# A change to a kernel

A Trainium2 kernel in raw Bass. Each change is traced through the code before it is run; then its result is given, and at the end why.

## The inputs

From the reference program:

~~~python
D_MODEL = 1024
BATCH = 1
SEQ = 256
DEPTH = 1
N_META = 16
BLOCK = 128
PAD_FRONT = BLOCK - N_META
N_HEADS = 8
QK_NOPE = 64
QK_ROPE = 32
V_DIM = 64
Q_LORA = 256
KV_LORA = 128
ROPE_THETA = 10000.0
ATTN_SCALE = (QK_NOPE + QK_ROPE) ** -0.5
ATTN_WIDTH = N_HEADS * V_DIM
CONV_DIM = 512
CONV_GROUPS = 8
CONV_W = 3
MIX_WIDTH = ATTN_WIDTH + CONV_DIM
IN_COLS = Q_LORA + KV_LORA + QK_ROPE + 3 * CONV_DIM
SPLITS = [Q_LORA, Q_LORA + KV_LORA, Q_LORA + KV_LORA + QK_ROPE,
          Q_LORA + KV_LORA + QK_ROPE + CONV_DIM, Q_LORA + KV_LORA + QK_ROPE + 2 * CONV_DIM]
N_GROUPS = 4
EXPERTS_PER_GROUP = 8
N_EXPERTS = N_GROUPS * EXPERTS_PER_GROUP
TOP_K = 2
D_FF = 256
EPS = 1e-6
NEG_INF = -1e30
LRU_WIDTH = D_MODEL
LRU_BLOCKS = 16
LRU_BLOCK_W = LRU_WIDTH // LRU_BLOCKS
LRU_C = 8.0
CONV_W_2 = 4
ATT_HEADS = 16
ATT_HEAD_DIM = 64
ATT_WIDTH = ATT_HEADS * ATT_HEAD_DIM
Q_BLOCK = 128
D_FF_2 = 4 * D_MODEL
PLE_DIM = 256
NORM_EPS = 1e-6
IN_WIDTH = sum(IN_SPLITS)
def setup_inputs(seed=0):
    out = dict(first_inputs(seed))
    for name, value in second_inputs(seed + 1).items():
        if name != "x":
            out[name + "_2"] = value
    return out
def setup_inputs(seed=0):
    import zlib
    import numpy as np
    out = dict(_drawn_inputs(seed))
    spreads = {}
    factors = {'b_group_router': 4.257,
     'b_expert_router': 2.755,
     'norm_mix_g_2': 7.537,
     'conv_b_2': 3.743,
     'b_rgate_2': 31.076,
     'b_igate_2': 23.48,
     'norm_mlp_g_2': 16.132,
     'norm_ple_g_2': 200.0,
     'norm_final_g_2': 22.251,
     'p_2': 8.426,
     'w_ple_gate_2': 18.304,
     'w_ple_2': 8.485}
    for name, (base, spread) in spreads.items():
        noise = np.random.default_rng([zlib.crc32(name.encode()), seed]).standard_normal(out[name].shape)
        drawn = base * np.exp(spread * noise) if base else spread * noise
        out[name] = __import__('jax').numpy.asarray(drawn.astype(out[name].dtype))
    for name, factor in factors.items():
        out[name] = (out[name] * factor).astype(out[name].dtype)
    return out
~~~

## The kernel

This version passes the check below. Parts that the changes do not touch are left out, as marked.

~~~python
import math
from contextlib import ExitStack
import numpy as np
import concourse.bass as bass
from concourse import mybir
F32 = mybir.dt.float32
F32R = mybir.dt.float32r
BF16 = mybir.dt.bfloat16
I32 = mybir.dt.int32
U32 = mybir.dt.uint32
ALU = mybir.AluOpType
ACT = mybir.ActivationFunctionType
AX = mybir.AxisListType
P = 128
D = 1024
DC = D // P
S = 256
META = 16
T = S + META
TT = S // P
EPS = 1e-6
HEADS, NOPE, ROPE, VD = 8, 64, 32, 64
QD = NOPE + ROPE
Q_LORA, KV_LORA, CONV = 256, 128, 512
ATTN = HEADS * VD
# ... lines 26 to 38 left out
SLAB = 2048
RING = 12
RING2 = 8
NB = 4
# ... lines 43 to 51 left out
FIRST1 = {name: min(u for u, (i, _, _) in enumerate(UNITS1) if i == s) for s, (name, _) in enumerate(SLABS1)}
WOVEN = FIRST1["xin0"]
# ... lines 54 to 69 left out
U_V, U_GLRU, U_GATT, U_BRL, U_BRA, U_OUT, U_P, U_MLP, U_PLE = 32, 40, 48, 56, 64, 72, 80, 82, 146
# ... lines 71 to 74 left out
def offsets(table):
    at, out = 0, {}
# ... lines 77 to 83 left out
SQ_AT, _ = offsets(NORMS)
NORM_NO = {name: i for i, (name, _) in enumerate(NORMS)}
NCH = dict(NORMS)
SPLITS = [("cq", 2), ("ckv", 1), ("shared", 2), ("y_lru", 8), ("p2", 2), ("y_att", 8)]
SP_AT, _ = offsets(SPLITS)
NSP = dict(SPLITS)
IN_PLACE = ("y_lru", "y_att")
VALUE_AT, _ = offsets([(name, 0 if name in IN_PLACE else n) for name, n in SPLITS])
def build(nc, A, out):
    ctx = ExitStack()
    with ctx:
# ... lines 95 to 106 left out
        def mark(name):
            engine = next(e for e, names in MARKS.items() if name in names)
            return ev(f"{engine}_mark"), MARKS[engine].index(name) + 1
# ... lines 110 to 115 left out
        def ev(name):
            if name not in made:
                made[name] = ctx.enter_context(nc.semaphore(name))
            return made[name]
# ... lines 120 to 125 left out
        HH = sb("HH", [P, 2, S], F32R)
        HL = sb("HL", [P, 2, S], F32R)
# ... lines 128 to 131 left out
        cos_t = sb("cos_t", [P, T])
        sin_t = sb("sin_t", [P, T])
        ident = sb("ident", [P, P])
        ones = sb("ones", [P, P])
        before = sb("before", [P, P])
        swap = sb("swap", [QD, QD])
# ... lines 138 to 154 left out
        warm = sb("warm", [1, 5])
        small_lru = sb("small_lru", [P, 5 * DC])
        overflow = sb("overflow", [1, 1], I32)
        ps = ctx.enter_context(nc.psum_tensor("ps", [P, 8, 512], F32))
# ... lines 159 to 168 left out
        kpe = ar(0, T)
        cq = ar(272, 2 * T).rearrange("p (c t) -> p c t", c=2)
# ... lines 171 to 173 left out
        vtok = hT[:].rearrange("p c t -> p (c t)")[:, 0:3 * ATTN].rearrange("p (k n) -> p k n", k=3)
        qcat = ar(3200, HEADS * S).rearrange("p (h t) -> p h t", h=HEADS)
        kcat = ar(5248, HEADS * T).rearrange("p (h t) -> p h t", h=HEADS)
        prob = ar(7424, 2 * T).rearrange("p (b t) -> p b t", b=2)
        def probT(b):
            t = (ar(7968, 3 * P), XT[:].rearrange("p b t -> p (b t)")[:, 0:3 * P])[b]
            return t.rearrange("p (k t) -> p k t", k=3)
        rope_a = ar(272, 2 * S)
        sq1 = lambda k: ar(2176 + T * k, T)
        mix_sq = lambda k: (ar(S * k, S) if k < 4 else (std, rstd, cos_t, sin_t)[k - 4][:, 0:S])
        mixed_scaled = lambda t: (ar(0, D), ar(7424, D))[t]
        mix_std, mix_root = stat[:, 24:28], stat[:, 28:32]
# ... lines 186 to 190 left out
        h1 = ar(2048, TT * D).rearrange("p (k d) -> p k d", k=TT)
# ... lines 192 to 211 left out
        def att_buf(i):
            g = (0, 4, 7)[i // 4]
            at = Z0 + g * SLAB + (i % 4) * 512
# ... lines 215 to 219 left out
        def cum(b):
            at = Z0 + 6 * SLAB + b * 2 * (S + 1)
            return big[:, at:at + 2 * (S + 1)].rearrange("p (h k) -> p h k", h=2)
        def att(b):
            at = (Z0 + 6 * SLAB + 4 * (S + 1), Z0 + 7 * SLAB + 512)[b]
            return big[:, at:at + 2 * S].rearrange("p (h k) -> p h k", h=2)
        def p_tok(t):
            at = Z0 + 7 * SLAB + 1536 + t * 256
            return big[:, at:at + 256]
# ... lines 229 to 234 left out
        mix_hi = [sel_part(0), sel_part(1), xh2[:, 6, :], xh2[:, 7, :], HH[:, 0, :], HH[:, 1, :], xh2[:, 2, :], xh2[:, 3, :]]
        mix_lo = [sel_part(2), sel_part(3), xl2[:, 6, :], xl2[:, 7, :], HL[:, 0, :], HL[:, 1, :], xl2[:, 2, :], xl2[:, 3, :]]
        mix_in = lambda k: yc[:, k, :] if k < 4 else ps[:, (k - 4) // 2, (k % 2) * S:(k % 2 + 1) * S]
        mix_gain = lambda k: g1("conv_out_norm", k) if k < 4 else g1("attn_out_norm", k - 4)
        def in_mix(k):
            return (0, 4, 5, 1, 2, 3, 6, 7).index(k) + 1
        by_row = lambda a: a.rearrange("p (c q) -> p q c", c=DC)
        in_order = lambda a: a.rearrange("p (q c) -> p q c", c=DC)
# ... lines 243 to 248 stand in the diff
            if name == "kv":
                v = s[:, 0:8 * 160].rearrange("p (c n) -> p c n", c=DC)
                o = buf.rearrange("p (c n) -> p c n", c=DC)
                if j == 0:
                    return v[:, :, 0:P], o
                rep = v[:, :, P:P + ROPE].unsqueeze(2).to_broadcast([P, DC, 4, ROPE])
                return rep, buf.rearrange("p (c r n) -> p c r n", c=DC, r=4)
            if name == "uq":
                v = s[:, 0:2 * 768].rearrange("p (c n) -> p c n", c=2)
                return v[:, :, j * QD:(j + 1) * QD], buf[:, 0:2 * QD].rearrange("p (c n) -> p c n", c=2)
            if name == "ukv":
                v = s[:, 0:D].rearrange("p (h two n) -> p two h n", h=HEADS, two=2)
                return v, buf.rearrange("p (two h n) -> p two h n", h=HEADS, two=2)
# ... lines 262 to 284 left out
        def taken1(u_no):
            names = [UNITS1[k][1] for k in range(u_no + 1) if UNITS1[k][1] not in UNCOUNTED]
            mine = names[-1] in BY_VECTOR
            n = sum((x in BY_VECTOR) == mine for x in names)
            return ev("unit_taken_by_vector" if mine else "unit_taken_by_scalar"), n
# ... lines 290 to 318 left out
        def expert_slabs(queue, parity):
            for q in range(QUADS):
                for s in range(parity, RING, 2):
                    if q == 0:
                        last = max(i for i in range(N1) if (i + SHIFT1) % RING == s)
                        queue.wait_ge(ev("unit_split"), LAST1[last] + 1)
# ... lines 325 to 496 left out
        def _(act):
            s = nc.scalar
            act.dma_start(pos_int[0:1, :], A["positions"]).then_inc(ev("pos_loaded"), 16)
            def high1(u_no):
                if u_no >= U1:
                    return
                if u_no >= NB:
                    act.wait_ge(ev("unit_used"), u_no - NB + 1)
                act.wait_ge(*slab1(UNITS1[u_no][0]))
                src, dst = pack1(u_no, WH[:, u_no % NB, :])
                s.activation(dst, src, ACT.Copy).then_inc(ev("unit_high"), 1)
            def high2(v):
                if v >= U2:
                    return
                act.wait_ge(ev("unit_used"), U1 + v - NB + 1)
                act.wait_ge(*slab2(UNITS2[v][0]))
                src, dst = pack2(v, WH[:, v % NB, :])
                s.activation(dst, src, ACT.Copy).then_inc(ev("unit_high"), 1)
            def take1(u_no, dst, func=ACT.Copy, rows=P, n=T, scale=1.0):
                act.wait_ge(ev("unit_used"), u_no + 1)
                s.activation(dst, ps[0:rows, bank1(u_no), 0:n], func, scale=scale).then_inc(ev("unit_taken_by_scalar"), 1)
# ... lines 518 to 521 left out
            def root_of_mean(name, n):
# ... lines 523 to 525 left out
                s.activation(std[:, 0:n], ps[:, 7, 0:n], ACT.Sqrt, scale=1.0 / (NCH[name] * P), bias=EPS)\
                    .then_inc(ev("std_ready"), 1)
            def high_in_place(src, c, units):
                act.wait_ge(ev("unit_used"), U1 + units)
                s.activation(xh2[:, c, :], src[:, c, :], ACT.Copy).then_inc(ev("split_high"), 1)
            def highs(name, dsts, n, wait=None):
                if wait:
                    act.wait_ge(*wait)
                for c, dst in enumerate(dsts):
                    k = SP_AT[name] + c
                    act.wait_ge(ev("split_value"), VALUE_AT[name] + c + 1)
                    s.activation(dst, XT[:, k % 2, 0:n], ACT.Copy).then_inc(ev("split_high"), 1)
            act.wait_ge(*const("ones"))
            square_root_ahead(0)
            for t in range(TT):
# ... lines 541 to 543 left out
                s.activation(xs(1, t), xs(0, t), ACT.Sqrt, scale=1.0 / D, bias=EPS).then_inc(ev("x_std"), 1)
                if t == 0:
                    act.wait_ge(*mark("meta_square"))
# ... lines 547 to 554 left out
            for k in range(1, NB - 1):
                high1(k)
            for k, dst in enumerate((cq[:, 0, :], cq[:, 1, :], ckv, kpe)):
                high1(k + 3)
                if k < 3:
                    act.wait_ge(ev("unit_used"), k + 1)
                    if k < 2:
                        square("cq", k, ps[:, bank1(k), META:T], S)
# ... lines 563 to 565 left out
                if k == 2:
                    root_of_mean("cq", S)
            highs("cq", [HH[:, c, :] for c in range(2)], S)
            def rope_table(j):
                act.wait_ge(ev("angle_reduced"), j + 1)
                s.activation((sin_t, cos_t)[j][NOPE:QD, :], (ang_k, ang)[j][NOPE:QD, :], ACT.Sin)\
                    .then_inc(ev("rope_table"), 1)
            for k in range(4):
                high1(k + 7)
                take1(FIRST1["gc0"] + k, u[:, k, :])
                if k == 0:
                    root_of_mean("ckv", T)
# ... lines 578 to 604 stand in the diff
                    act.wait_ge(ev("prob_turned"), n - 1)
                s.activation(prob[:, b, 0:keys], ps[:, 4 + b, 0:keys], ACT.Exp, scale=-1.0,
                             bias=small[:, 6 + b:7 + b], accum_out=small[:, 8 + b:9 + b]).then_inc(ev("exp_done"), 1)
            def mix_high(k):
                if k < 4:
                    act.wait_ge(ev("unit_taken_by_vector"), 4 + k + 1)
                    if k >= 2:
                        act.wait_ge(ev("unit_used"), WOVEN + 8)
                else:
# ... lines 614 to 626 stand in the diff
                s.activation(probT(b)[0:META, 2, :], ps[0:META, 6 + b, 3 * P:4 * P], ACT.Copy)\
                    .then_inc(ev("probT_ready"), 1)
                if n + 2 < HEADS * TT:
                    exps(n + 2)
                if n % 2 == 0:
                    high1(WOVEN + 3 + n // 2)
                if n in (9, 11, 13, 15):
                    mix_high((n - 9) // 2)
                if n == 10:
                    mix_high(4)
                    mix_high(5)
            high1(WOVEN + 11)
            mix_high(6)
            mix_high(7)
            square_root_ahead(3)
            u0 = FIRST1["or0"]
# ... lines 643 to 656 stand in the diff
                act.wait_ge(ev("mixed"), t + 1)
                s.activation(junk, h1[:, t, :], ACT.Square, accum_out=st(0, t)).then_inc(ev("tok_square"), 1)
                act.wait_ge(ev("tok_square"), t + 1)
                s.activation(st(1, t), st(0, t), ACT.Sqrt, scale=1.0 / D, bias=EPS).then_inc(ev("tok_std"), 1)
                if t == 0:
                    for k in range(3):
                        high1(u0 + 4 + k)
            for t in range(TT):
                act.wait_ge(ev("h_mixed"), t + 1)
                s.activation(junk, h1[:, t, :], ACT.Square, accum_out=st(3, t)).then_inc(ev("tok_square"), 1)
                act.wait_ge(ev("tok_square"), 1 * TT + t + 1)
                s.activation(st(4, t), st(3, t), ACT.Sqrt, scale=1.0 / D, bias=EPS).then_inc(ev("tok_std"), 1)
            of_chunk = lambda c: ps[:, 4 + c % 4, (c // 4) * S:(c // 4 + 1) * S]
            act.wait_ge(ev("unit_used"), FIRST1["or1"] + 2)
# ... lines 671 to 675 left out
            for c in range(DC):
                turned(0, c)
                s.activation(xh2[:, c, :], of_chunk(c), ACT.Copy, scale=g1("pre_ffn_norm", c))\
                    .then_inc(ev("turned_high"), 1)
            act.wait_ge(*mark("ffn_in_root"))
# ... lines 681 to 683 left out
            u0 = FIRST1["shg"]
            high1(u0 + 3)
            high1(u0 + 4)
            act.wait_ge(ev("unit_used"), u0 + 2)
            for t in range(TT):
                s.activation(sact[:, t, :], ps[:, 1 + t, 0:FF], ACT.Silu, scale=st(5, t)).then_inc(ev("sh_gate"), 1)
            high1(u0 + 5)
            def gathered(n, o, c, bank):
                act.wait_ge(ev("gathered"), n + 1)
                for k in range(2):
                    s.activation(xg[:, o % 2, c + k, :], ps[:, bank, k * 2 * SLOTS:(k + 1) * 2 * SLOTS], ACT.Copy,
                                 scale=gain_pc[:, c + k:c + k + 1]).then_inc(ev("xg_by_scalar"), 1)
            act.wait_ge(ev("gain_pc_loaded"), 16)
            def gathered_first(half):
                act.wait_ge(ev("gathered"), 2 * half + 1)
                for c in range(4):
                    s.activation(xg[:, 0, c, half * SLOTS:(half + 1) * SLOTS],
                                 ps[:, (5, 7)[half], c * SLOTS:(c + 1) * SLOTS], ACT.Copy,
                                 scale=gain_pc[:, c:c + 1]).then_inc(ev("xg_by_scalar"), 1)
            gathered_first(0)
            gathered_first(1)
            act.wait_ge(*mark("group_centred"))
            s.activation(r_ge, r_g4, ACT.Exp).then_inc(ev("scalar_mark"), 1)
            act.wait_ge(*mark("pair_diff"))
            s.activation(r_s(5), r_s(4), ACT.Exp).then_inc(ev("scalar_mark"), 1)
# ... lines 709 to 711 left out
            def rows_of(q):
# ... lines 713 to 715 left out
                s.activation(yrow[:, 0:512], ps[:, 2, :], ACT.Copy).then_inc(ev("rows_by_scalar"), 1)
# ... lines 717 to 725 left out
            for q in range(1, QUADS):
# ... lines 727 to 733 left out
                if q == 4:
                    act.wait_ge(*mark("lambda_abs"))
# ... lines 736 to 808 left out
            def sigmoids(n):
                keys = (n % TT + 1) * P
# ... lines 811 to 828 left out
            for n in range(HEADS2):
# ... lines 830 to 833 left out
                keys = (n % TT + 1) * P
# ... lines 835 to 857 left out
            def turned_rows(no, t):
                for k in range(2):
                    act.wait_ge(ev("rows_turned"), 4 * no + 2 * t + k + 1)
                    bank = (4 if no == 0 else 0) + 2 * t + k
# ... lines 862 to 915 left out
        def _(dve):
            v = nc.vector
            steps = [0]
            def chain(ins):
                steps[0] += 1
                ins.then_inc(ev("vector_step"), 1)
                dve.wait_ge(ev("vector_step"), steps[0])
            def low1(u_no):
                if u_no >= U1:
                    return
                dve.wait_ge(ev("unit_high"), u_no + 1)
                src, h = pack1(u_no, WH[:, u_no % NB, :])
                _, dst = pack1(u_no, WL[:, u_no % NB, :])
                v.tensor_tensor(dst, src, h.bitcast(F32), ALU.subtract).then_inc(ev("unit_split"), 1)
# ... lines 930 to 935 left out
                v.tensor_tensor(dst, src, h.bitcast(F32), ALU.subtract).then_inc(ev("unit_split"), 1)
# ... lines 937 to 956 left out
            def low_in_place(name, src, c):
                dve.wait_ge(ev("split_high"), SP_AT[name] + c + 1)
# ... lines 959 to 967 left out
            v.tensor_tensor_reduce(meta_junk[0:META, :], x_tok[0:META, 2, :], x_tok[0:META, 2, :], 1.0, 0.0, ALU.mult,
                                   ALU.add, xs(0, 2)[0:META, :]).then_inc(ev("vector_mark"), 1)
            dve.wait_ge(ev("pos_loaded"), 16)
            v.tensor_scalar(pos_row[0:1, META:T], pos_int[0:1, :], float(META), None, ALU.add)\
                .then_inc(ev("vector_mark"), 1)
# ... lines 973 to 975 left out
            dve.wait_ge(*mark("meta_std"))
# ... lines 977 to 997 left out
            rows = slice(NOPE, QD)
            angp = ps[rows, 6, 0:T]
            kr_a = rope_a[rows, 0:T]
            def reduce_angle(k):
# ... lines 1002 to 1008 left out
                for part in (p2, p3):
                    chain(v.scalar_tensor_tensor(out=dst[rows, :], in0=tmp, scalar=-part, in1=dst[rows, :],
                                                 op0=ALU.mult, op1=ALU.add))
                chain(v.tensor_scalar(dst[rows, :], dst[rows, :], turn * two_pi, lim, ALU.add, ALU.min))
                v.tensor_scalar(dst[rows, :], dst[rows, :], -lim, None, ALU.max).then_inc(ev("angle_reduced"), 1)
            for k in range(1, 5):
                low1(k)
            dve.wait_ge(*mark("angles"))
            reduce_angle(0)
            low1(5)
            reduce_angle(1)
            low1(6)
            root("cq", S)
            split("cq", scaled([cq[:, c, META:T] for c in range(2)], [g1("q_norm", c) for c in range(2)], S),
                  ch(HL, 0, 2), S, ch(HH, 0, 2))
            low1(7)
            root("ckv", T)
            split("ckv", scaled([ckv], [g1("kv_norm")], T), [KL[:, 0:T]], T, [KH[:, 0:T]])
            for k in range(8, 11):
                low1(k)
            dve.wait_ge(ev("vrows_turned"), 2)
            v.tensor_copy(vec2[:], ps[:, 4, 0:NV2]).then_inc(ev("vecs_ready"), 1)
            dve.wait_ge(*mark("router_high"))
            v.tensor_tensor(router_lo, w_router, router_hi.bitcast(F32), ALU.subtract)\
                .then_inc(ev("vector_mark"), 1)
# ... lines 1034 to 1046 stand in the diff
                    dve.wait_ge(ev("q_roped"), j)
                dve.wait_ge(ev("q_swapped"), j + 1)
# ... lines 1049 to 1055 stand in the diff
            def take_woven(i):
                un = WOVEN + i
                dve.wait_ge(ev("unit_used"), un + 1)
                if i < 4:
                    v.tensor_tensor(u[:, i, :], ps[:, bank1(un), 0:T], u[:, i, :], ALU.mult)\
                        .then_inc(ev("unit_taken_by_vector"), 1)
                    dve.wait_ge(ev("unit_taken_by_vector"), i + 1)
                    w = lambda tap: g1("conv_w", 4 * tap + i)
                    chain(v.tensor_scalar(yc[:, i, :], u[:, i, META:T], w(2), None, ALU.mult))
                    for back in (1, 2):
                        chain(v.scalar_tensor_tensor(out=yc[:, i, :], in0=u[:, i, META - back:T - back],
                                                     scalar=w(2 - back), in1=yc[:, i, :], op0=ALU.mult, op1=ALU.add))
                else:
                    v.tensor_tensor(yc[:, i - 4, :], ps[:, bank1(un), META:T], yc[:, i - 4, :], ALU.mult)\
                        .then_inc(ev("unit_taken_by_vector"), 1)
            def mix_low(k):
                dve.wait_ge(ev("mix_high"), in_mix(k))
                if k < 4:
                    dve.wait_ge(ev("unit_taken_by_vector"), 4 + k + 1)
                else:
                    dve.wait_ge(ev("mix_square"), in_mix(k | 1))
# ... lines 1077 to 1086 stand in the diff
                if n == 0:
                    dve.wait_ge(*const("masks"))
                if n >= 2:
                    dve.wait_ge(ev("exp_done"), n - 1)
# ... lines 1091 to 1117 stand in the diff
                    mix_low(4)
                    mix_low(5)
            mix_low(3)
            low1(WOVEN + 11)
            mix_low(6)
            mix_low(7)
            u0 = FIRST1["or0"]
            low1(u0)
            low1(u0 + 1)
            dve.wait_ge(*mark("mix_std"))
            v.reciprocal(mix_root, mix_std).then_inc(ev("vector_mark"), 1)
            low1(u0 + 2)
            low1(u0 + 3)
            dve.wait_ge(ev("gain_mix_loaded"), 16)
            dve.wait_ge(ev("h_loaded"), 16 * TT)
            dve.wait_ge(*mark("mix_root"))
            for t in range(TT):
                dve.wait_ge(*((ev("mix_summed"), 2) if t == 0 else (ev("unit_used"), u0 + 4)))
                dve.wait_ge(ev("conv_kept"), t + 1)
                h_t = h1[:, t, :].rearrange("p (b n) -> p b n", b=2)
                v.scalar_tensor_tensor(out=h_t, in0=ps[:, 2 * t:2 * t + 2, :], scalar=mix_root[:, 2 + t:3 + t], in1=h_t,
                                       op0=ALU.mult, op1=ALU.add).then_inc(ev("mixed"), 1)
# ... lines 1140 to 1143 left out
                v.scalar_tensor_tensor(out=h1[:, t, :], in0=mixed_scaled(t), scalar=st(2, t), in1=h_tok[:, t, :],
                                       op0=ALU.mult, op1=ALU.add).then_inc(ev("h_mixed"), 1)
                low1(u0 + 4 + t)
            dve.wait_ge(ev("tok_std"), 2 * TT)
            v.reciprocal(st(5), st(4)).then_inc(ev("vector_mark"), 1)
# ... lines 1149 to 1154 left out
            u0 = FIRST1["shg"]
# ... lines 1156 to 1159 left out
            dve.wait_ge(*mark("routed"))
            dve.wait_ge(*const("rank_or"))
            dve.wait_ge(ev("router_loaded"), 64)
            dve.wait_ge(*mark("ffn_in_root"))
# ... lines 1164 to 1174 left out
            v.tensor_tensor(r_g4, glog, bc(r_s(0), GROUPS), ALU.subtract).then_inc(ev("vector_mark"), 1)
# ... lines 1176 to 1195 left out
            v.tensor_tensor(r_m, r_oh1, r_oh2, ALU.add).then_inc(ev("vector_mark"), 1)
            v.tensor_tensor(r_s(4), top8[:, :, 1], top8[:, :, 0], ALU.subtract).then_inc(ev("vector_mark"), 1)
# ... lines 1198 to 1226 left out
            v.tensor_scalar(overflow[:], r_s(8)[0:1, 0:1], CAP + 0.5, None, ALU.is_gt).then_inc(ev("vector_mark"), 1)
# ... lines 1228 to 1280 left out
                v.tensor_tensor(sc(1), lam, sc(0), ALU.min).then_inc(ev("vector_mark"), 1)
# ... lines 1282 to 1415 left out
            def mask(n):
                keys = (n % TT + 1) * P
# ... lines 1418 to 1425 left out
            for n in range(HEADS2):
                j, qt = divmod(n, TT)
                keys = (qt + 1) * P
# ... lines 1429 to 1464 left out
            def low_rows(no, t):
                for k in range(2):
                    dve.wait_ge(ev("rows_high"), 4 * no + 2 * t + k + 1)
                    bank = (4 if no == 0 else 0) + 2 * t + k
# ... lines 1469 to 1488 left out
            def add_and_scale(t, n, value, gain, done):
                part = slice(n * 512, (n + 1) * 512)
# ... lines 1491 to 1555 left out
        def _(pe):
            mm = nc.tensor.matmul
# ... lines 1558 to 1561 left out
            def columns(b, bank, hi, lo, n, step=P, chunks=DC, arrived=None, arriving=DC, event="split_low"):
                for c in range(chunks):
                    if arrived is not None and c < arriving:
                        pe.wait_ge(ev(event), arrived + c + 1)
# ... lines 1566 to 1569 left out
            def unit1(u_no, hi, lo, n, arrived=None, **k):
                pe.wait_ge(ev("unit_split"), u_no + 1)
                if u_no >= 4:
                    pe.wait_ge(*taken1(u_no - 4))
                columns(u_no % NB, bank1(u_no), hi, lo, n, arrived=arrived, **k).then_inc(ev("unit_used"), 1)
            def woven_unit(u_no, c0, c1):
                if c0 == 0:
                    pe.wait_ge(ev("unit_split"), u_no + 1)
                    if u_no >= WOVEN + 2:
                        pe.wait_ge(ev("unit_taken_by_vector"), u_no - WOVEN - 1)
                b = u_no % NB
                for c in range(c0, c1):
                    w = slice(c * P, (c + 1) * P)
                    last = triple(ps[:, bank1(u_no), 0:T], WH[:, b, w], WL[:, b, w], xh1[:, c, :], xl1[:, c, :], c == 0,
                                  c == DC - 1)
                if c1 == DC:
                    last.then_inc(ev("unit_used"), 1)
            def norm(name, n):
                if NORM_NO[name]:
                    pe.wait_ge(ev("std_ready"), NORM_NO[name])
# ... lines 1590 to 1596 left out
            first = lambda c: tr(ps[:, c, META:META + P], x_tok[:, 0, c * P:(c + 1) * P], ident[:])
# ... lines 1598 to 1605 left out
            for c in range(DC):
                tr(ps[:, c, 0:META], x_tok[0:META, 2, c * P:(c + 1) * P], ident[0:META, 0:META])
            pe.wait_ge(ev("x_normed"), 3)
            for c in range(DC):
                tr(ps[:, c, META + P:T], x_tok[:, 1, c * P:(c + 1) * P], ident[:]).then_inc(ev("x_turned"), 1)
            pe.wait_ge(*const("ones"))
            pe.wait_ge(*const("swap"))
            for k in range(8):
                unit1(k, xh1, xl1, T, arrived=0 if k < 2 else None, event="x_low")
                if k == 0:
                    pe.wait_ge(*const("meta_pos"))
                    pe.wait_ge(*mark("pos_ready"))
                    mm(ps[0:QD, 6, 0:T], inv_row[0:1, 0:QD], pos_row[0:1, :], start=True, stop=True)\
                        .then_inc(ev("tensor_mark"), 1)
                if k == 2:
                    norm("cq", S)
                if k == 3:
                    pe.wait_ge(ev("vec2_loaded"), 16 * len(VEC2))
                    tr(ps[:, 4, 0:NV2], vrow2[0:NV2, :], ident[0:NV2, 0:NV2]).then_inc(ev("vrows_turned"), 1)
                if k == 4:
                    norm("ckv", T)
                if k == 5:
# ... lines 1628 to 1665 stand in the diff
                mm(ps[:, k, :], KH[:, tk], WH[:, b, w], start=True, stop=False)
# ... lines 1667 to 1740 stand in the diff
            def triple_rows(o, h, l, b, n, first, last, skip=False):
                w = slice(n * 512, (n + 1) * 512)
# ... lines 1743 to 1766 stand in the diff
                    mm(ps[:, bank, 0:width], flat[:, 0:P], flat[:, 0:width], start=True, stop=True)
            def turn_rows(x, no):
                for t in range(TT):
                    if no == 0 and t == 1:
                        keep_busy(18, 1)
                    pe.wait_ge(ev("tok_normed" if no else "h_mixed"), t + 1)
                    for k in range(4):
# ... lines 1774 to 1779 left out
            turn_rows(h1, 0)
            pe.wait_ge(*mark("router_low"))
            nr = GROUPS + EXPERTS
            for c in range(DC):
# ... lines 1784 to 1786 left out
                for t in range(TT):
                    tk = slice(t * P, (t + 1) * P)
                    mm(ps[:, 3 * t, 0:2 * nr], xh2[:, c, tk], router[:, c, :], start=c == 0, stop=False,
                       skip_group_check=True)
                    last = mm(ps[:, 3 * t, 0:nr], xl2[:, c, tk], router_hi[:, c, :], start=False, stop=c == DC - 1,
                              skip_group_check=True)
            last.then_inc(ev("tensor_mark"), 1)
            u0 = FIRST1["shg"]
            def shared_unit(k, c0=0, c1=4):
                pe.wait_ge(ev("unit_split"), u0 + k + 1)
                up, j = divmod(k, 2)
                b = (u0 + k) % NB
                for c in range(4 * j + c0, 4 * j + c1):
                    w = slice((c % 4) * FF, (c % 4 + 1) * FF)
                    for t in range(TT):
                        tk = slice(t * P, (t + 1) * P)
# ... lines 1803 to 1810 left out
            pe.wait_ge(*mark("chosen_ready"))
# ... lines 1812 to 1814 left out
            mm(o(1), before[:], r_m[:, 1, :], start=False, stop=True).then_inc(ev("tensor_mark"), 1)
            mm(o(2), ones[:], r_m[:, 0, :], start=True, stop=False)
            mm(o(2), ones[:], r_m[:, 1, :], start=False, stop=True).then_inc(ev("tensor_mark"), 1)
# ... lines 1818 to 1903 left out
            for k in range(2):
                un = u0 + 4 + k
                pe.wait_ge(ev("unit_split"), un + 1)
                for t in range(TT):
                    tk = slice(t * P, (t + 1) * P)
# ... lines 1909 to 2016 left out
            def token_unit(v_no, c, t, hi, lo, banks, first, last):
                pe.wait_ge(ev("unit_split"), U1 + v_no + 1)
                tk = slice(t * P, (t + 1) * P)
# ... lines 2020 to 2030 left out
            def z_scores(n):
                j, qt = divmod(n, TT)
                keys = (qt + 1) * P
# ... lines 2034 to 2041 left out
            def weigh_values(n):
                j, qt = divmod(n, TT)
                nk = qt + 1
                pe.wait_ge(ev("attT_ready"), n + 1)
                if qt == 0 and j:
                    pe.wait_ge(ev("y_att_taken"), j)
                for h in range(2):
                    o = ps[64 * h:64 * h + 64, 4, qt * P:(qt + 1) * P]
                    for k in range(nk):
                        a = (h * nk + k) * P
                        last = mm(o, vtok2[:, k, (2 * j + h) * DH2:(2 * j + h + 1) * DH2], attT(n % 2)[:, a:a + P],
                                  start=k == 0, stop=k == nk - 1, skip_group_check=True)
                last.then_inc(ev("y_att"), 1)
            def gate_rows(n, t):
                i = n // 2
                un = U_GATT + i
# ... lines 2058 to 2062 left out
                tk = slice(t * P, (t + 1) * P)
# ... lines 2064 to 2070 left out
            for n in range(HEADS2):
                j, qt = divmod(n, TT)
# ... lines 2073 to 2202 left out
~~~

## The check

Each version is built for the chip and then run in the instruction-level simulator with its race detector on. The run must end, and the outputs must be finite and agree with the reference within bounds. A version can fail by a data race, a semaphore race, a deadlock, NaN or inf, wrong values, a read of memory that it has not written, or a refusal by the build. The simulator fills memory that was never written with NaN and refuses most reads of bytes that still belong to an earlier tile. The race detector takes semaphore waits and drains, with what follows from them, as order. Queue order serves between TensorE's matmuls and transposes, except in the row-tile case below; on another engine it does not order a compute instruction's write after an earlier compute instruction's read, whatever the distance. It also counts as data races, when nothing orders them, two engines on one PSUM bank and 32-partition quadrant, reads included; two matmuls from different row tiles of one tiling mode into one bank and quadrant; and two Pool instructions in which different Q7 cores both read or both write the same 16 partitions, the cores being counted from each operand's start partition. A wait on an engine's compute instruction covers its earlier compute instructions. Most reads of SBUF or PSUM bytes last written under another tensor's name are refused, padding included.

## Change 1, to the kernel above

~~~diff
--- before.py
+++ after.py
@@ -243,6 +243,13 @@
         def pcn(ap, c=DC):
             return ap.rearrange("(c p) n -> p c n", p=P)
         w_in, w_uq, w_ukv, w_out = A["w_in"][0], A["w_uq"][0], A["w_ukv"][0], A["w_out"][0]
+        def turn1(n):
+            pair, i = divmod(n, 2 * TT)
+            return 2 * pair + i % 2, i // 2
+        def swap_bank(j):
+            return (4, 5, 1, 1)[j]
+        def keys_of_turn(n):
+            return META + (turn1(n)[1] + 1) * P
         def pack1(u_no, buf):
             i, name, j = UNITS1[u_no]
             s = slot((i + SHIFT1) % RING)
@@ -578,27 +585,35 @@
                     highs("ckv", [KH[:, 0:T]], T, (ev("k_padded"), 2))
                 if k == 1:
                     rope_table(0)
+                if k == 3:
+                    rope_table(1)
                 if k == 2:
                     act.wait_ge(ev("router_loaded"), 64)
                     s.activation(router_hi, w_router, ACT.Copy).then_inc(ev("scalar_mark"), 1)
             u0 = FIRST1["uq"]
             for k in range(HEADS):
-                high1(u0 + 3 + k)
-                if k == 2:
-                    rope_table(1)
+                if u0 + 3 + k < WOVEN:
+                    high1(u0 + 3 + k)
                 take1(u0 + k, qcat[0:QD, k, :], rows=QD, n=S, scale=SCALE1)
+            high1(WOVEN)
             for h in range(HEADS):
                 act.wait_ge(ev("nope_keys"), h + 1)
                 if h == 0:
                     act.wait_ge(ev("rope_table"), 2)
+                if h == 4:
+                    high1(WOVEN + 1)
                 s.activation(kcat[0:NOPE, h, :], ps[0:NOPE, h % 4, 0:T], ACT.Copy)\
                     .then_inc(ev("nope_keys_taken"), 1)
-            for k in range(3):
+            s.activation(warm[0:1, 2:3], ones[0:1, 0:1], ACT.Exp)
+            def take_value_rows(k):
                 act.wait_ge(*((ev("values"), k + 1) if k < 2 else (ev("unit_used"), FIRST1["ukv"] + 1)))
                 s.activation(vtok[:, k, :], ps[:, k, :], ACT.Copy).then_inc(ev("values_ready"), 1)
-            high1(WOVEN + 2)
+            def spread_keys(h0, h1_):
+                act.wait_ge(*mark("rope_keys"))
+                first = kcat[NOPE:QD, 0, :].unsqueeze(1).to_broadcast([ROPE, h1_ - h0, T])
+                s.activation(kcat[NOPE:QD, h0:h1_, :], first, ACT.Copy).then_inc(ev("keys_spread"), 1)
             def exps(n):
-                keys = META + (n % TT + 1) * P
+                keys = keys_of_turn(n)
                 b = n % 2
                 act.wait_ge(ev("neg_max"), n + 1)
                 if n >= 2:
@@ -614,13 +629,19 @@
                     act.wait_ge(ev("att_out"), HEADS if k < 6 else HEADS * TT)
                 s.activation(mix_hi[k], mix_in(k), ACT.Copy, scale=mix_gain(k)).then_inc(ev("mix_high"), 1)
                 s.activation(mix_sq(k), mix_in(k), ACT.Square).then_inc(ev("mix_square"), 1)
+            for k in range(3):
+                take_value_rows(k)
             exps(0)
+            high1(WOVEN + 2)
             exps(1)
+            spread_keys(2, 4)
             for n in range(HEADS * TT):
+                if n in (1, 3):
+                    spread_keys(n + 3, n + 5)
                 act.wait_ge(ev("prob_turned"), n + 1)
                 if n >= 2:
-                    act.wait_ge(ev("att_out"), n - 1)
-                full = n % TT + 1
+                    act.wait_ge(ev("att_out"), n - n % 2)
+                full = turn1(n)[1] + 1
                 b = n % 2
                 s.activation(probT(b)[:, 0:full, :], ps[:, 6 + b, 0:full * P].rearrange("p (k t) -> p k t", k=full),
                              ACT.Copy)
@@ -643,14 +664,14 @@
             high1(u0)
             high1(u0 + 1)
             act.wait_ge(*mark("mix_sums"))
-            s.activation(mix_std, ps[:, 3, 504:508], ACT.Sqrt, scale=1.0 / CONV, bias=EPS).then_inc(ev("scalar_mark"), 1)
+            s.activation(mix_std, ps[:, 5, 504:508], ACT.Sqrt, scale=1.0 / CONV, bias=EPS).then_inc(ev("scalar_mark"), 1)
             high1(u0 + 2)
             high1(u0 + 3)
             act.wait_ge(*mark("mix_root"))
             two_banks = lambda a: a.rearrange("p (b n) -> p b n", b=2)
             for t in range(TT):
                 act.wait_ge(*((ev("mix_summed"), 1) if t == 0 else (ev("unit_used"), u0)))
-                s.activation(two_banks(h1[:, t, :]), ps[:, 4 + 2 * t:6 + 2 * t, :], ACT.Copy, scale=mix_root[:, t:t + 1])\
+                s.activation(two_banks(h1[:, t, :]), ps[:, 2 + 4 * t:4 + 4 * t, :], ACT.Copy, scale=mix_root[:, t:t + 1])\
                     .then_inc(ev("conv_kept"), 1)
             junk2 = junk.rearrange("p (b n) -> p b n", b=2)
             for t in range(TT):
@@ -1034,13 +1055,16 @@
             u0 = FIRST1["uq"]
             for k in range(6):
                 low1(u0 + 3 + k)
-            dve.wait_ge(*mark("kpe_swapped"))
-            dve.wait_ge(ev("rope_table"), 2)
-            v.tensor_tensor(kr_a, ps[rows, 5, 0:T], sin_t[rows, :], ALU.mult).then_inc(ev("vector_mark"), 1)
-            chain(v.tensor_tensor(kpe[rows, :], kpe[rows, :], cos_t[rows, :], ALU.mult))
-            dve.wait_ge(*mark("kpe_sines"))
-            v.tensor_tensor(kcat[rows, :, :], kpe[rows, :].unsqueeze(1).to_broadcast([ROPE, HEADS, T]),
-                            kr_a.unsqueeze(1).to_broadcast([ROPE, HEADS, T]), ALU.add).then_inc(ev("vector_mark"), 1)
+                if k == 1:
+                    dve.wait_ge(*mark("kpe_swapped"))
+                    dve.wait_ge(ev("rope_table"), 2)
+                    v.tensor_tensor(kr_a, ps[rows, 5, 0:T], sin_t[rows, :], ALU.mult).then_inc(ev("vector_mark"), 1)
+                    chain(v.tensor_tensor(kpe[rows, :], kpe[rows, :], cos_t[rows, :], ALU.mult))
+                if k == 3:
+                    dve.wait_ge(*mark("kpe_sines"))
+                    v.tensor_tensor(kcat[rows, 0:2, :], kpe[rows, :].unsqueeze(1).to_broadcast([ROPE, 2, T]),
+                                    kr_a.unsqueeze(1).to_broadcast([ROPE, 2, T]), ALU.add)\
+                        .then_inc(ev("vector_mark"), 1)
             dve.wait_ge(*mark("rope_keys"))
             def rope_queries(j):
                 if j:
@@ -1049,7 +1073,7 @@
                 qq = qcat[rows, 2 * j:2 * j + 2, :]
                 both = lambda t: t[rows, META:T].unsqueeze(1).to_broadcast([ROPE, 2, S])
                 tmp = rope_a[rows, :].rearrange("p (h t) -> p h t", h=2)
-                sw = ps[rows, 4 + j, :].rearrange("p (h t) -> p h t", h=2)
+                sw = ps[rows, swap_bank(j), :].rearrange("p (h t) -> p h t", h=2)
                 chain(v.tensor_tensor(tmp, sw, both(sin_t), ALU.mult))
                 chain(v.tensor_tensor(qq, qq, both(cos_t), ALU.mult))
                 v.tensor_tensor(qq, qq, tmp, ALU.add).then_inc(ev("q_roped"), 1)
@@ -1077,10 +1101,10 @@
                 v.scalar_tensor_tensor(out=mix_lo[k], in0=mix_in(k), scalar=mix_gain(k), in1=mix_hi[k].bitcast(F32),
                                        op0=ALU.mult, op1=ALU.subtract).then_inc(ev("mix_low"), 1)
             rope_queries(0)
+            rope_queries(1)
             low1(WOVEN)
-            rope_queries(1)
             def negative_max(n):
-                keys = META + (n % TT + 1) * P
+                keys = keys_of_turn(n)
                 b = n % 2
                 sc = ps[:, 4 + b, 0:keys]
                 dve.wait_ge(ev("scores"), n + 1)
@@ -1091,27 +1115,30 @@
                 v.tensor_tensor_reduce(sc, sc, masks[:, META + S - keys:META + S], -1.0, 3e38, ALU.add, ALU.min,
                                        small[:, 6 + b:7 + b]).then_inc(ev("neg_max"), 1)
             def normalise(n):
-                keys = META + (n % TT + 1) * P
+                keys = keys_of_turn(n)
                 b = n % 2
                 dve.wait_ge(ev("exp_done"), n + 1)
                 chain(v.reciprocal(small[:, 10 + b:11 + b], small[:, 8 + b:9 + b]))
                 v.tensor_scalar(prob[:, b, 0:keys], prob[:, b, 0:keys], small[:, 10 + b:11 + b], None, ALU.mult)\
                     .then_inc(ev("prob_ready"), 1)
             negative_max(0)
-            rope_queries(2)
             negative_max(1)
+            low1(WOVEN + 1)
             normalise(0)
-            low1(WOVEN + 1)
-            rope_queries(3)
             low1(WOVEN + 2)
             for n in range(HEADS * TT):
                 if n + 2 < HEADS * TT:
                     negative_max(n + 2)
                 if n + 1 < HEADS * TT:
                     normalise(n + 1)
+                if n == 14:
+                    take_woven(7)
                 if n % 2 == 0:
                     low1(WOVEN + 3 + n // 2)
-                    take_woven(n // 2)
+                    if n < 14:
+                        take_woven(n // 2)
+                if n in (1, 5):
+                    rope_queries(2 + n // 4)
                 if n in (10, 12, 14):
                     mix_low((n - 10) // 2)
                 if n == 11:
@@ -1628,38 +1655,34 @@
                     pe.wait_ge(ev("unit_taken_by_scalar"), 4)
                     mm(ps[0:QD, 5, 0:T], swap[:], kpe[0:QD, :], start=True, stop=True).then_inc(ev("tensor_mark"), 1)
             u0 = FIRST1["uq"]
-            for k in range(HEADS):
-                unit1(u0 + k, HH, HL, S, arrived=SP_AT["cq"] if k == 0 else None, chunks=2, step=QD)
             def swap_queries(j):
                 pe.wait_ge(*taken1(u0 + 2 * j + 1))
                 if j == 0:
                     pe.wait_ge(ev("vecs_ready"), 2)
                 if j == 1:
                     pe.wait_ge(*mark("kpe_sines"))
-                if j == 2:
-                    pe.wait_ge(ev("angle_reduced"), 2)
                 if j == 3:
-                    pe.wait_ge(ev("std_ready"), 2)
-                mm(ps[0:QD, 4 + j, :], swap[:], qcat[0:QD, 2 * j:2 * j + 2, :].rearrange("p h t -> p (h t)"),
+                    pe.wait_ge(ev("q_roped"), 3)
+                mm(ps[0:QD, swap_bank(j), :], swap[:], qcat[0:QD, 2 * j:2 * j + 2, :].rearrange("p h t -> p (h t)"),
                    start=True, stop=True).then_inc(ev("q_swapped"), 1)
-            swap_queries(0)
+            for k in range(HEADS):
+                unit1(u0 + k, HH, HL, S, arrived=SP_AT["cq"] if k == 0 else None, chunks=2, step=QD)
+                if k in (4, 6):
+                    swap_queries(k // 2 - 2)
             uk = FIRST1["ukv"]
             pe.wait_ge(ev("unit_split"), uk + 1)
             pe.wait_ge(ev("split_low"), SP_AT["ckv"] + 1)
             pe.wait_ge(ev("k_padded"), 2)
-            pe.wait_ge(*taken1(uk - 1))
             b = uk % NB
             for h in range(HEADS):
-                if h >= 4:
+                if h < 4:
+                    pe.wait_ge(*taken1(u0 + 4 + h))
+                else:
                     pe.wait_ge(ev("nope_keys_taken"), h - 3)
                 w = slice(h * NOPE, h * NOPE + P)
                 triple(ps[:, h % 4, 0:T], WH[:, b, w], WL[:, b, w], KH[:, 0:T], KL[:, 0:T], True, True)\
                     .then_inc(ev("nope_keys"), 1)
-                if h == 3:
-                    swap_queries(1)
-                    swap_queries(2)
-                    swap_queries(3)
-            for k in range(3):
+            def make_values(k):
                 w = slice(HEADS * NOPE, UNIT)
                 tk = slice(k * P, (k + 1) * P)
                 pe.wait_ge(ev("nope_keys_taken"), 4 + k + 1)
@@ -1667,74 +1690,50 @@
                 mm(ps[:, k, :], KH[:, tk], WL[:, b, w], start=False, stop=False)
                 mm(ps[:, k, :], KL[:, tk], WH[:, b, w], start=False, stop=True)\
                     .then_inc(ev("values" if k < 2 else "unit_used"), 1)
-            pe.wait_ge(ev("nope_keys_taken"), HEADS)
             def scores(n):
-                h, qt = divmod(n, TT)
-                keys = META + (qt + 1) * P
+                h, qt = turn1(n)
+                keys = keys_of_turn(n)
                 if n >= 2:
                     pe.wait_ge(ev("exp_done"), n - 1)
                 if n < 2:
                     pe.wait_ge(*mark("rope_keys"))
+                    pe.wait_ge(ev("nope_keys_taken"), n + 1)
                     pe.wait_ge(ev("q_roped"), n + 1)
-                elif h % 2 == 0 and qt == 0:
-                    pe.wait_ge(ev("q_roped"), h // 2 + 1)
+                elif n % 4 == 0:
+                    pe.wait_ge(ev("q_roped"), n // 4 + 1)
+                    pe.wait_ge(ev("keys_spread"), n // 4)
                 mm(ps[:, 4 + n % 2, 0:keys], qcat[0:QD, h, qt * P:(qt + 1) * P], kcat[0:QD, h, 0:keys],
                    start=True, stop=True).then_inc(ev("scores"), 1)
             def turn_probs(n):
-                qt = n % TT
+                qt = turn1(n)[1]
                 b = n % 2
                 pe.wait_ge(ev("prob_ready"), n + 1)
                 if n >= 2:
                     pe.wait_ge(ev("probT_ready"), n - 1)
                 else:
-                    pe.wait_ge(ev("q_roped"), 3 + n)
+                    pe.wait_ge(*((ev("angle_reduced"), 2) if n == 0 else (ev("std_ready"), 2)))
                 for k in range(qt + 1):
                     tr(ps[:, 6 + b, k * P:(k + 1) * P], prob[:, b, k * P:(k + 1) * P], ident[:])
                 tr(ps[0:META, 6 + b, 3 * P:4 * P], prob[:, b, (qt + 1) * P:(qt + 1) * P + META], ident[:])\
                     .then_inc(ev("prob_turned"), 1)
-            def weigh_values(n):
-                h, qt = divmod(n, TT)
-                pe.wait_ge(ev("probT_ready"), n + 1)
-                j = h // 2
+            def weigh_pair(m):
+                j, qt = divmod(m, TT)
+                pe.wait_ge(ev("probT_ready"), 2 * m + 2)
                 at = (j % 2) * S + qt * P
-                o = ps[(h % 2) * VD:(h % 2 + 1) * VD, j // 2, at:at + P]
-                vs = slice(h * VD, (h + 1) * VD)
-                pT = probT(n % 2)
+                o = lambda e: ps[e * VD:(e + 1) * VD, j // 2, at:at + P]
+                vs = lambda e: slice((2 * j + e) * VD, (2 * j + e + 1) * VD)
                 for k in range(qt + 1):
-                    mm(o, vtok[:, k, vs], pT[:, k, :], start=k == 0, stop=False, skip_group_check=True)
-                mm(o, vtok[0:META, qt + 1, vs], pT[0:META, 2, :], start=False, stop=True, skip_group_check=True)\
-                    .then_inc(ev("att_out"), 1)
+                    for e in range(2):
+                        mm(o(e), vtok[:, k, vs(e)], probT(e)[:, k, :], start=k == 0, stop=False, skip_group_check=True)
+                for e in range(2):
+                    mm(o(e), vtok[0:META, qt + 1, vs(e)], probT(e)[0:META, 2, :], start=False, stop=True,
+                       skip_group_check=True).then_inc(ev("att_out"), 1)
             def mix_sum(branch):
                 pe.wait_ge(ev("mix_added"), branch + 1)
                 for t in range(TT):
                     at = 504 + 2 * branch + t
-                    last = mm(ps[:, 3, at:at + 1], mix_sq(4 * branch)[:, t * P:(t + 1) * P], ones[:, 0:1],
+                    last = mm(ps[:, 5, at:at + 1], mix_sq(4 * branch)[:, t * P:(t + 1) * P], ones[:, 0:1],
                               start=True, stop=True, skip_group_check=True)
-                return last
-            scores(0)
-            woven_unit(WOVEN, 0, 4)
-            scores(1)
-            woven_unit(WOVEN, 4, DC)
-            pe.wait_ge(ev("values_ready"), 3)
-            for n in range(HEADS * TT):
-                un, part = WOVEN + 1 + n // 2, 4 * (n % 2)
-                if n + 2 < HEADS * TT:
-                    scores(n + 2)
-                turn_probs(n)
-                if n < 14:
-                    woven_unit(un, part, part + 2)
-                if n:
-                    weigh_values(n - 1)
-                if n < 14:
-                    woven_unit(un, part + 2, part + 4)
-            weigh_values(HEADS * TT - 1)
-            def mix_rows(k, t, banks):
-                un = FIRST1["or2"] + k
-                pe.wait_ge(ev("unit_split"), un + 1)
-                tk = slice(t * P, (t + 1) * P)
-                for n in range(2):
-                    last = triple_rows(ps[:, banks + 2 * t + n, :], mix_hi[k][:, tk], mix_lo[k][:, tk], un % NB, n,
-                                       k % 4 == 0, k % 4 == 3)
                 return last
             def used_after(last):
                 last.then_inc(ev("unit_used"), 1)
@@ -1743,24 +1742,54 @@
                 mm(o, h, WH[:, b, w], start=first, stop=False, skip_group_check=skip)
                 mm(o, l, WH[:, b, w], start=False, stop=False, skip_group_check=skip)
                 return mm(o, h, WL[:, b, w], start=False, stop=last, skip_group_check=skip)
+            def mix_rows(k, t, bank):
+                un = FIRST1["or2"] + k
+                pe.wait_ge(ev("unit_split"), un + 1)
+                tk = slice(t * P, (t + 1) * P)
+                for n in range(2):
+                    last = triple_rows(ps[:, bank + n, :], mix_hi[k][:, tk], mix_lo[k][:, tk], un % NB, n,
+                                       k % 4 == 0, k % 4 == 3)
+                return last
+            def mix_conv(k, t):
+                pe.wait_ge(ev("mix_low"), in_mix(k))
+                return mix_rows(k, t, (2, 6)[t])
+            scores(0)
+            make_values(0)
+            scores(1)
+            make_values(1)
+            make_values(2)
+            woven_unit(WOVEN, 0, DC)
+            pe.wait_ge(ev("values_ready"), 3)
+            for n in range(HEADS * TT):
+                un, part = WOVEN + 1 + n // 2, 4 * (n % 2)
+                if n + 2 < HEADS * TT:
+                    scores(n + 2)
+                if n and n % 2 == 0:
+                    weigh_pair(n // 2 - 1)
+                turn_probs(n)
+                if n < 14:
+                    woven_unit(un, part, part + 4)
+                else:
+                    if n == 14:
+                        pe.wait_ge(ev("unit_taken_by_vector"), 8)
+                    mix_conv(n - 14, 0)
+                if n in (0, 4):
+                    swap_queries(2 + n // 4)
+            weigh_pair(HEADS * TT // 2 - 1)
+            mix_conv(2, 0)
+            mix_conv(3, 0).then_inc(ev("mix_summed"), 1)
             for k in range(4):
-                pe.wait_ge(ev("mix_low"), in_mix(k))
-                for t in range(TT):
-                    last = mix_rows(k, t, 4)
-                    if k == 3 and t == 0:
-                        last.then_inc(ev("mix_summed"), 1)
-                used_after(last)
+                used_after(mix_conv(k, 1))
                 if k == 2:
-                    pe.wait_ge(ev("unit_taken_by_vector"), 8)
                     mix_sum(0)
                     mix_sum(1).then_inc(ev("tensor_mark"), 1)
             pe.wait_ge(ev("mix_low"), in_mix(7))
             for k in range(4, 8):
                 last = mix_rows(k, 0, 0)
             last.then_inc(ev("mix_summed"), 1)
-            pe.wait_ge(*mark("mix_std"))
+            pe.wait_ge(ev("conv_kept"), 1)
             for k in range(4, 8):
-                used_after(mix_rows(k, 1, 0))
+                used_after(mix_rows(k, 1, 2))
             def keep_busy(n, bank, width=512):
                 flat = router[:].rearrange("p c n -> p (c n)")
                 for _ in range(n):
~~~

### Trace

1. The diff in order.
- New helpers: `turn1`, `swap_bank` = (4, 5, 1, 1) and `keys_of_turn`. Turns now alternate the two heads of a pair.
- ScalarE prologue: `rope_table(1)` moves earlier, `high1(WOVEN)` precedes the nope-key loop, and `high1(WOVEN+1)` sits at h == 4. `take_value_rows` and `spread_keys` are new, the latter with semaphore `keys_spread`.
- ScalarE attention loop: spreads at n = 1 and 3; `att_out` is waited to `n - n % 2`.
- ScalarE mixing: `mix_std` from bank 5, `conv_kept` from banks 2-3 and 6-7.
- VectorE: rope keys only for heads 0-1 and earlier; `rope_queries(2)`, `(3)` at n = 1 and 5; `take_woven(7)` before `low1` at n = 14.
- TensorE: swaps inside the uq loop, and nope keys gated per bank. `make_values` is split out, `nope_keys_taken >= HEADS` is removed, and `scores`, `turn_probs` and `weigh_pair` change.
- TensorE mixing: sums go to bank 5, conv rows to banks 2-3 and 6-7, attention rows to 0-1 and 2-3.

2. Unit numbers. Units 0-3 are cq, cq, ckv and kpe; 4-7 are taken from `gc0`; uq is 8-15, `uk` = 16, `WOVEN` = 17. VectorE lows `u0+3 .. u0+8` = 11..16, then `low1(17)`. ScalarE's guard `u0 + 3 + k < WOVEN` issues 11..16, followed by 17, 18, 19. The sequence matches on both engines. `high1(20)` at n = 0 needs `unit_used` 17, given by `make_values(2)`, which precedes the loop. No cycle arises.

3. Turn map. n = 0,1,2,3 gives (head, qt) = (0,0),(1,0),(0,1),(1,1); n = 8 gives (4,0); n = 15 gives (7,1). Hence b = n % 2 is the head parity, matching `probT(e)` in `weigh_pair`. `weigh_pair(0)` waits `probT_ready >= 2`, reads turns 0 and 1, and adds 2 to `att_out`. At n = 2 and 3 ScalarE waits for 2; at n = 14 and 15 for 14, reached by `weigh_pair(6)`, issued at n = 14 before `turn_probs(14)`. Both buffers are free when rewritten.

4. Do the spread keys arrive? `spread_keys(2,4)` gives 1, n = 1 gives (4,6), n = 3 gives (6,8). `scores(4)` waits `keys_spread >= 1`, `scores(8)` 2, `scores(12)` 3. `scores(12)` is issued at n = 10, long after. The copy's source is head 0's rope rows, ordered by `mark("rope_keys")`. The nope rows of heads 2-7 are earlier ScalarE instructions, covered by the same wait. Closed.

5. Swap bank 1. `swap_queries(2)` at n = 0 writes bank 1 after `values_ready >= 3`. `swap_queries(3)` at n = 4 waits `q_roped >= 3`, so VectorE has finished reading. Attention output reaches bank 1 first in `weigh_pair(4)` at n = 10, after `scores(12)` has waited `q_roped >= 4`. That wait orders the last read.

6. Nope keys. Head h writes bank h % 4. For h < 4, `taken1(u0+4+h)` = units 12..15; for h = 4..7, `nope_keys_taken` 1..4. ScalarE then reads head 4 in bank 0, 5 in bank 1, 6 in bank 2 and 7 in bank 3, bringing the count to 5, 6, 7, 8.

7. `make_values(k)` writes bank k after `nope_keys_taken >= 4 + k + 1`, so 5, 6, 7. Banks 0, 1 and 2 are each covered. Bank 3's reader is head 7, count 8, and no values unit needs it.

8. Which bank does `woven_unit(WOVEN, ...)` write? The definition of `bank1` is left out, so the kernel before the change must tell. There, unit 17 was issued after values had gone to banks 0, 1 and 2 but before `values_ready >= 3`; ScalarE could still be reading those three. Banks 4 and 5 held scores 0 and 1, and 6 and 7 held swaps with roping unfinished. Only bank 3 is consistent with that version passing. There its earlier reader, head 7's key copy, was closed by the now removed `pe.wait_ge(ev("nope_keys_taken"), HEADS)`.

9. Does anything replace that wait? TensorE's order before unit 17 is now:
- `scores(0)`, `scores(1)`: marks, `nope_keys_taken` 1 and 2, `q_roped` 1 and 2.
- `make_values(0..2)`: counts 5, 6, 7.
- `woven_unit(WOVEN, 0, DC)`: `unit_split >= 18`; the `unit_taken_by_vector` wait applies only from `WOVEN + 2`.
`values_ready >= 3` comes after the woven unit.

10. Could `unit_split >= 18` imply it? `low1(17)` on VectorE waits `unit_high >= 18`. `high1(WOVEN)` on ScalarE stands before `for h in range(HEADS)`, so it precedes every key copy. VectorE's earlier waits (`rope_table`, `kpe_swapped`, `q_swapped`) concern the rope path; `negative_max(0)` stands after `low1(WOVEN)`. Even `high1(WOVEN+1)` at h == 4 would not cover h = 7. The largest count known to TensorE is 7. A wait on an engine's compute instruction covers its earlier compute instructions, not the next one.

11. The pair is therefore TensorE writing `ps[:, 3, 0:272]` on all partitions, and ScalarE reading `ps[0:64, 3, 0:272]` for head 7. They share a bank and quadrants 0 and 1. The Trainium skill's PSUM page says such two-engine accesses are not arbitrated and must be guarded by bank and quadrant. It is also a write after an unfinished read at the same addresses.

12. The remaining places. `mix_conv` at n = 14 waits `unit_taken_by_vector >= 8`; `take_woven(7)` needs `unit_used` 25, given by the woven unit finished at n = 13, and VectorE reaches it without waiting on mixing. Bank 5 for the sums: score 15 was exhausted before `prob_ready` 16. Banks 6-7 for conv t = 1 follow `probT_ready >= 16` in `weigh_pair(7)`. Attention rows t = 1 in banks 2-3 wait `conv_kept >= 1`. `mix_low` counts 1, 4, 5, 6 have producers ahead of them. These close.

13. Forecast: value mapping and progress look sound. The one open access is unit 17's write to bank 3 against head 7's ScalarE copy, left without order by the removed wait to 8. The bank is inferred rather than printed, but every other choice conflicts with the earlier passing order. A data race is expected to be reported first.

Verdict before the run: it fails with a data race (chance of passing: 8 in 100).

### Result

The version failed with a data race.

~~~text
PsumBankConflict: PSUM bank conflict (core 0): PE WRITE(ps) and the earlier Activation READ(ps) both use PSUM bank 3, partitions 0-31, and nothing orders them: the earlier instruction is Activation instruction #69 and engine PE is only synchronized with Activation instructions through #68.
Prior Instruction I-776 : ACT Activation wait:S[nope_keys]>=8 out=[dt.float32@big_set+31728:[[33024, 64], [1, 272]]] in=[dt.float32@ps_set+1536:[[4096, 64], [1, 272]], 0, 1, 0] func=ActivationFunctionType.Copy  update:S[nope_keys_taken]++1
Current Instruction I-4231 :  PE Matmult wait:S[unit_split]>=18 out=[dt.float32@ps_set+1536:[[4096, 128], [1, 272]]] in=[dt.float32r@XH_set:[[2176, 128], [1, 272]], dt.float32r@WH_set+1024:[[4096, 128], [1, 128]]] start_tensor_calc=True stop_tensor_calc=False tile_size=(128, 128) tile_position=(0, 0) 
~~~

## Trying a fix

Steps 9 to 11 found this fault. ACT #69 is head 7's key copy from bank 3 (`nope_keys` 8); PE is ordered only through #68, count 7 from `make_values(2)`. I-4231 is unit 17. The repair can supply count 8 before that write; no later wait can cure it.

~~~diff
--- before.py
+++ after.py
@@ -1759,4 +1759,5 @@
             make_values(1)
             make_values(2)
+            pe.wait_ge(ev("nope_keys_taken"), HEADS)
             woven_unit(WOVEN, 0, DC)
             pe.wait_ge(ev("values_ready"), 3)
~~~

Count 8 is raised by the very copy that reads bank 3, so unit 17's write follows it. All eight `nope_keys` increments precede the wait on TensorE, and ScalarE's copies need only earlier units, the rope tables and slabs, so no cycle should arise. No count changes. The remaining risk is a later fault that the first report hid, in the reordered attention pairs or the moved mixing banks; their printed waits appear to close. Chance of passing: 85 in 100.

The patched version passed the check.

The run confirms the cause: with the wait for `HEADS` before `woven_unit(WOVEN, 0, DC)` the check passes, and the patched version was not run on a chip. The patch cures the fault. It forbids only the overlap of unit 17 with head 7's key copy, which was the fault, and leaves the smaller waits and the new order of the change in place. Moving `pe.wait_ge(ev("values_ready"), 3)` above the woven unit would also order the two, but would wait for the value copies as well.

## Why change 1 failed

Before the change, `pe.wait_ge(ev("nope_keys_taken"), HEADS)` stood ahead of `scores(0)` and the first woven unit, and protected bank 3. The rule, from the Trainium skill's PSUM page, is that two engines on one bank and quadrant are not arbitrated. A chip would be harmed whenever the two overlap, by a collision error or by keys overwritten before they are copied (not run).

The trace in hindsight. The forecast was right. Steps 8 to 10 decided it. Step 8 inferred bank 3 although `bank1` is left out; the message settles this. Step 10's "The largest count known to TensorE is 7" is confirmed by it too.

Step 12 is false in "VectorE reaches it without waiting on mixing". Before `take_woven(7)`, VectorE runs `mix_low(0)` at n = 10, `mix_low(4)` and `mix_low(5)` at n = 11 and `mix_low(1)` at n = 12, which wait for `mix_high` counts 1, 2, 3 and 4. ScalarE issues those by n = 11 without needing `mix_conv`, so no cycle follows.

The patched version settles for the simulator that the other places the trace closed do not fail there.

To carry over. When a wait for all of a set of PSUM readers is removed and smaller per-bank waits stay, find for each bank and quadrant the last reader's count, and check that the next TensorE write there is ordered after it, by a wait for that count or by another wait from which it follows, including a bank that no per-bank wait serves.
